# Decoder layer step with gated convolutions, memory attention and a feed-forward block

A Trainium2 kernel in raw Bass, and a series of changes to it. Each change is traced through the code, then its result is given.

The kernel gives each engine its own instruction stream and orders the streams with semaphores alone. TensorE fills four two-bank PSUM tiles `acc` in rotation; `acc_done` counts the uses it has finished, `acc_read` counts the uses that have been read, and `free(use)` holds a use back until the use four before it has been read. ScalarE and VectorE split fp32 values into a high and a low float32r part, and TensorE sums three products of these parts. In the loop over four heads TensorE makes queries, scores and outputs, ScalarE does the Exp and issues loads and stores, and VectorE does maxima, low parts, convolution taps and the sample scores. SBUF buffers sit at hand-chosen offsets and many share bytes, so each reuse must be ordered behind the last reader or writer.

## The inputs

The reference program's inputs, by name, type and shape:

~~~text
x_prompt: float32 [1, 512, 1024]
x_sample: float32 [8, 1, 1024]
mem_prompt: float32 [1, 256, 1024]
cache_mem_k: float32 [1, 8, 256, 4, 256]
cache_mem_v: float32 [1, 8, 256, 4, 256]
state_conv_a: float32 [1, 8, 2, 1024]
state_conv_b: float32 [1, 8, 30, 1024]
norm_mix: float32 [1, 1024]
w_in: float32 [1, 1024, 9216]
b_gate: float32 [1, 3072]
conv_a_w: float32 [1, 3, 1024]
w_out_a: float32 [1, 1024, 1024]
conv_b_w: float32 [1, 31, 1024]
conv_b_bias: float32 [1, 1024]
ln_b_g: float32 [1, 1024]
ln_b_b: float32 [1, 1024]
w_out_b: float32 [1, 1024, 1024]
norm_mem: float32 [1, 1024]
w_k: float32 [1, 1024, 4, 256]
w_v: float32 [1, 1024, 4, 256]
w_out_x: float32 [1, 1024, 1024]
w_o: float32 [1, 1024, 1024]
norm_ffn: float32 [1, 1024]
w_ff_gate: float32 [1, 1024, 2816]
w_ff_up: float32 [1, 1024, 2816]
w_ff_down: float32 [1, 2816, 1024]
norm_final: float32 [1024]
~~~

## The kernel

This version passes the check below. Parts that the changes do not touch are left out, as marked.

~~~python
import itertools
from contextlib import ExitStack
import numpy as np
import concourse.bass as bass
from concourse import mybir
P = 128
D = 1024
KT = D // P
TP, TS = 512, 8
TOK = TP + TS
HALF = TOK // 2
N_MEM, NH, DH = 256, 4, 256
K_A, K_B = 3, 31
D_FF = 2816
FT = D_FF // P
CW = 256
HK = KT // 2
EPS = 1e-6
BATCHES = ((0, 2), (2, 4), (4, 7))
PAD = K_B - 1
SLOT = PAD + TOK
SG = 2 + TOK
MA = 16
WARM = 16
COL_AB, COL_AC, COL_AX, COL_BV, COL_BG, COL_Q, COL_GATE = (n * D for n in range(7))
BR_A, BR_B, BR_X = range(3)
(R_CB, R_MIX, R_BG, R_CA, R_CBIAS, R_LNG, R_LNB, R_FFN, R_MEM, R_ALL) = (
    0, 31, 32, 35, 38, 39, 40, 41, 42, 43)
PAR = R_MEM * KT
C_KV, C_B, C_Q, C_CX, C_X, C_BA, C_A, C_GB, C_OB, C_WO, C_F, C_D, C_END = (
    0, 8, 16, 20, 28, 36, 40, 48, 52, 56, 60, 82, 94)
C_DMA = C_B + 2
def number_uses():
    T, n = {}, 0
    def use(name, count=1):
        nonlocal n
        T[name] = n
        n += count
# ... lines 39 to 86 left out
def decoder_step(nc, x_prompt, x_sample, mem_prompt, cache_mem_k, cache_mem_v, state_conv_a,
# ... lines 88 to 92 left out
    ALU, ACT, AX = mybir.AluOpType, mybir.ActivationFunctionType, mybir.AxisListType
    T = number_uses()
    def chunks(w):
        return w.rearrange("(k p) n -> p k n", p=P)
# ... lines 97 to 100 left out
    wfg, wfu, wfd = (chunks(w[0]) for w in (w_ff_gate, w_ff_up, w_ff_down))
    kcache, vcache = (c[0].rearrange("s m h e -> (s m) (h e)").rearrange("(p a) c -> p a c", a=MA)
                      for c in (cache_mem_k, cache_mem_v))
    kout, vout = (o[0, 0].rearrange("m h e -> m (h e)").rearrange("(t p) c -> p t c", p=P)
# ... lines 105 to 108 left out
    sc_dram = nc.dram_tensor("sc_scratch", [NH, P, MA], f32).ap()
    p_dram = nc.dram_tensor("p_scratch", [NH, P, MA], f32).ap()
    SB_ROWS = TS * PAD // 2
    base = -(-nc.sbuf_base // 32) * 32
    used = {}
    def align(off):
        return -(-off // 32) * 32
    def at(name, shape, dt, off):
        size = 4 * int(np.prod(shape[1:]))
        used[name] = off + size
        return nc.alloc_sbuf_tensor_at(name, shape, dt, offset=base + off)
    CH_B = KT * CW * 4
    o_raw, o_wh, o_wl = 0, 2 * CH_B, 4 * CH_B
    o_bh = 6 * CH_B
    ACTV = KT * TOK
    BIG = 3 * ACTV
    o_bl = o_bh + 4 * BIG
    o_ub = o_bl + 4 * BIG
    o_mg = align(o_ub + 4 * (KT + 1) * SLOT)
    o_h = o_mg + 4 * ACTV
    o_sm = o_h + 4 * ACTV
    w_raw = at("w_raw", [P, 2, KT, CW], f32, o_raw)
    w_h = at("w_h", [P, 2, KT, CW], f32r, o_wh)
    w_l = at("w_l", [P, 2, KT, CW], f32r, o_wl)
    big_h = at("big_h", [P, BIG], f32r, o_bh)
    big_l = at("big_l", [P, BIG], f32r, o_bl)
    def part(big, n, words=ACTV, inner=TOK, skip=0):
        return big[:, n * ACTV + skip:n * ACTV + skip + words].rearrange("p (k t) -> p k t", t=inner)
    xn = [part(b, 0) for b in (big_h, big_l)]
    br = [part(b, 1) for b in (big_h, big_l)]
    zb = [part(b, 2) for b in (big_h, big_l)]
    mn = [part(b, 1, KT * N_MEM, N_MEM) for b in (big_h, big_l)]
    kT = [part(b, 2, KT * N_MEM, N_MEM) for b in (big_h, big_l)]
    vM = [part(b, 2, 2 * D, D, KT * N_MEM) for b in (big_h, big_l)]
    mid = [b[:, 0:FT * TOK].rearrange("p (k t) -> p k t", t=TOK) for b in (big_h, big_l)]
    mid_f = [b[:, 0:FT * TOK] for b in (big_h, big_l)]
    o_p2h, o_p2l = o_bh + 8 * ACTV, o_bl + 8 * ACTV
    x_st = at("x_st", [P, 4, D], f32, o_bh)
    xT = at("xT", [P, KT, TOK], f32, o_bl)
    nrm_2 = at("nrm_2", [P, KT, P], f32, o_p2h)
    xs_st = at("xs_st", [TS, D], f32, o_ub)
    hsum = at("hsum", [P, TOK], f32, o_p2l + 4 * D)
    tail = 4 * FT * TOK
    rms = at("rms", [P, TOK], f32, o_bh + tail)
    sgf = at("sgf", [P, 2, TOK], f32, o_bl + tail)
    ubyb = at("ubyb", [P, KT + 1, SLOT], f32, o_ub)
    merged = at("merged", [P, KT, TOK], f32, o_mg)
    yA = at("yA", [P, KT, TOK], f32, o_h)
    sgB = at("sgB", [P, KT, TOK], f32, o_h)
    h_sb = at("h_sb", [P, KT, TOK], f32, o_h)
    stage = [at(f"stage{n}", [P, D], f32, o_ub + 4 * D * n if n < 8 else o_h + 4 * D * (n - 6))
             for n in range(10)]
    par = at("par", [P, 3, P], f32, o_h)
    kv_f = at("kv_f", [P, 2, 2, CW], f32, o_h + 4 * D)
    gm_row = at("gm_row", [KT, P], f32, o_h + 8 * D)
    q_hl = [at(f"q_{n}", [P, 2, TOK], f32r, o_h + 8 * TOK * i) for i, n in enumerate("hl")]
    pt_hl = [at(f"pt_{n}", [P, 2, TP], f32r, o_h + 16 * TOK + 8 * TP * i) for i, n in enumerate("hl")]
    k_st = at("k_st", [P, MA, DH], f32, o_mg)
    v_st = [at("v_st0", [P, MA, DH], f32, o_mg), at("v_st1", [P, MA, DH], f32, o_p2h)]
    o_acc = at("o_acc", [P, 2, 2, DH], f32, o_p2l)
    ln_sum = at("ln_sum", [P, TOK], f32, o_p2l)
    uao = at("uao", [TS + 2, D], f32, o_p2h)
    hg = [at(f"hg_{n}", [P, KT, TOK], f32r, o_ub + 4 * ACTV * i) for i, n in enumerate("hl")]
    y_st = at("y_st", [P, 4, D], f32, o_ub)
    ys_st = at("ys_st", [TS, D], f32, o_ub + 16 * D)
    gfin = at("gfin", [P, D], f32, o_ub + 20 * D)
    junk = at("junk", [P, D], f32, o_ub + 24 * D)
    o = o_sm
    sg = at("sg", [P, 2, SG], f32, o)
    p_f = at("p_f", [P, 4, N_MEM], f32, o)
    nrm_t = at("nrm_t", [P, KT, P], f32, o)
    ubo = at("ubo", [PAD + TS, D], f32, o)
    o = align(o + 8 * SG)
    qrep = at("qrep", [P, 2, DH], f32, o)
    p32 = at("p32", [NH * TS, N_MEM], f32, o)
    o += 8 * DH
    ident = at("ident", [P, P], f32, o)
    o += 4 * P
    prm = at("prm", [P, R_ALL, KT], f32, o)
    o += 4 * KT * R_ALL
    ysb = at("ysb", [P, KT, TS], f32, o)
    o += 4 * KT * TS
    ysa = at("ysa", [P, KT, TS], f32, o)
    o += 4 * KT * TS
    ua_tail = at("ua_tail", [P, KT, TS + 2], f32, o)
    o += 4 * KT * (TS + 2)
    sc = at("sc", [P, NH, MA], f32, o)
    o += 256
    pT = at("pT", [P, NH, MA], f32, o)
    o += 256
    sel = at("sel", [P, TS], f32, o)
    o += 32
    ones = at("ones", [P, 8], f32, o)
    eps = ones[:, 4:5]
    o += 32
    st = at("st", [P, 64], f32, o)
    o += 256
    ss, rs_, mx, nb, rsum, rrec = (st[:, a:b] for a, b in ((0, 8), (8, 16), (16, 20), (20, 24), (24, 28), (28, 32)))
    mx32, nb32, rsum32, rrec32 = (st[0:NH * TS, 32 + n:33 + n] for n in range(4))
    ssy, rfin, t_ = st[:, 36:51], st[:, 51:56], st[:, 56:64]
    assert base + o <= nc.sbuf_usable_end, (base + o, nc.sbuf_usable_end)
    junk_norm = at("junk_norm", [P, D], f32, o_bh + 4 * (ACTV + KT * N_MEM))
    def flat(t):
        return t[:, :, :].rearrange("p a b -> p (a b)")
    prm_f, ubyb_f, merged_f, yA_f = flat(prm), flat(ubyb), flat(merged), flat(yA)
    def param(tile, row):
        if isinstance(tile, int):
            return prm[:, row, tile:tile + 1]
        return prm_f[:, bass.ds(tile + row * KT, 1)]
    ctx = ExitStack()
    with ctx:
        acc = [ctx.enter_context(nc.psum_tensor(f"acc{n}", [P, 2, 512], f32)) for n in range(4)]
        def sem(name):
            return ctx.enter_context(nc.semaphore(name))
# ... lines 223 to 229 left out
        w_rest = [sem("w_rest0"), sem("w_rest1")]
        w_first = sem("w_first")
        row_in = [sem(f"row_in{n}") for n in range(10)]
        gm_in = sem("gm_in")
        prow_in = sem("prow_in")
        const_made = sem("const_made")
        ident_made = sem("ident_made")
        stats_clear = sem("stats_clear")
        table_loaded = sem("table_loaded")
        refined = sem("refined")
        sumsq = sem("sumsq")
        meansq = sem("meansq")
        rootsq = sem("rootsq")
        row_scaled = sem("row_scaled")
        nrm_hi = sem("nrm_hi")
        nrm_lo = sem("nrm_lo")
        kv_hi = sem("kv_hi")
        mv_hi = sem("mv_hi")
        kv_lo = sem("kv_lo")
        kv_stored = [sem("kv_stored0"), sem("kv_stored1")]
        state_sum = sem("state_sum")
        pads = sem("pads")
        b_sig = sem("b_sig")
        ubo_stored = sem("ubo_stored")
        q_hi = sem("q_hi")
        at_hi = sem("at_hi")
        at_exp = sem("at_exp")
        at_max = sem("at_max")
        at_step = sem("at_step")
        k_loaded = [sem("k_loaded0"), sem("k_loaded1")]
        v_loaded = [[sem(f"v_loaded{h}{n}") for n in range(2)] for h in range(2)]
        k_used = sem("k_used")
        sel_made = sem("sel_made")
        sc_out = sem("sc_out")
        sc_rows = sem("sc_rows")
        p_out = sem("p_out")
        p_cols = sem("p_cols")
        v_step = sem("v_step")
        ss_max = sem("ss_max")
        ss_exp = sem("ss_exp")
        ss_step = sem("ss_step")
        cv_step = sem("cv_step")
        cs_step = sem("cs_step")
        c_copied = sem("c_copied")
        u_used = sem("u_used")
        ca_step = sem("ca_step")
        v_hi = sem("v_hi")
        uao_stored = sem("uao_stored")
        x_sig = sem("x_sig")
        ba_hi = sem("ba_hi")
        ba_lo = sem("ba_lo")
# ... lines 281 to 314 left out
        def halves(use):
            return acc[use % 4][:, :, 0:HALF]
        def turn(c):
            if isinstance(c, int):
                return (c - C_DMA) // 2 + 1
            i, per_pass, offset = c
            return i * (per_pass // 2) + ((offset - C_DMA) // 2 + 1)
        def ob(n):
            return T[f"ob{n // 2}"] + n % 2
        z_tmp = [ubyb[:, KT, 0:TOK], sg[:, 0, 0:TOK]]
        def two(ap):
            return ap.rearrange("p (h t) -> p h t", h=2)
        def f(ap):
            return ap.bitcast(f32)
        @block.sync
        def _(sp):
# ... lines 331 to 338 left out
            def rows(n, src):
                count = src.shape[0]
                sp.dma_start(stage[n][0:count, :], src).then_inc(row_in[n], 16)
            def x_rows(n):
                rows(2 + n, x_prompt[0, n * P:(n + 1) * P, :])
# ... lines 344 to 362 left out
            def pairs(c0, bodies, sources):
                with sp.Fori(0, bodies) as i:
                    for j in range(4):
                        src, col = sources[j % 2]
                        load((i, 4, c0 + j), j % 2, src, i * (2 * CW) + (col + (j // 2) * CW))
# ... lines 368 to 382 left out
            for j in range(4):
                load(C_WO + j, j % 2, wo, j * CW)
            sp.dma_start(conv_b_sample[0, :, 0:PAD - 1, :], state_conv_b[0, :, 1:PAD, :]).then_inc(stored, 16)
            sp.dma_start(conv_a_sample[0, :, 0:1, :], state_conv_a[0, :, 1:2, :]).then_inc(stored, 16)
            with sp.Fori(0, FT // 2) as i:
# ... lines 388 to 393 left out
            for s in range(2):
                sp.wait_ge(kv_stored[s], 16 * 4)
            sp.wait_ge(ubo_stored, 32)
            sp.wait_ge(uao_stored, 32)
            sp.wait_ge(y_out, 16 * 5)
        @block.gpsimd
        def _(pool):
# ... lines 401 to 409 left out
            nc.gpsimd.affine_select(out=sel[:, :], in_=sel[:, :], compare_op=ALU.is_ge, fill=0.0, base=0,
                                    pattern=[[-MA, TS]], channel_multiplier=1).then_inc(sel_made, 1)
            pool.wait_ge(sel_made, 2)
            nc.gpsimd.affine_select(out=sel[:, :], in_=sel[:, :], compare_op=ALU.is_ge, fill=0.0, base=MA - 1,
                                    pattern=[[MA, TS]], channel_multiplier=-1).then_inc(sel_made, 1)
            for c in range(C_DMA):
                if c >= 2:
# ... lines 417 to 428 left out
        def _(act):
            def done(use):
                act.wait_ge(acc_done, use + 1)
            def hi_part(slot):
                for s in range(2):
                    ks = slice(s * HK, (s + 1) * HK)
                    nc.scalar.activation(w_h[:, slot, ks, :], w_raw[:, slot, ks, :], ACT.Copy).then_inc(w_hi, 1)
            def negative(slot):
                nc.scalar.activation(w_l[:, slot, :, :], w_raw[:, slot, :, :], ACT.Copy, scale=-1.0).then_inc(w_neg, 1)
# ... lines 438 to 445 left out
            def split_in_loop(i, per_body, c0, j, last_use):
                act.wait_ge(w_loaded[j % 2], i * (8 * per_body) + 16 * ((c0 + j) // 2 + 1))
                act.wait_ge(hi_used, i * per_body + (c0 + j - 1))
                hi_part(j % 2)
                done(last_use)
                negative(j % 2)
            act.wait_ge(stats_clear, 1)
            nc.scalar.activation(rfin[:, 0:1], rfin[:, 0:1], ACT.Sqrt).then_inc(table_loaded, 1)
            act.dma_start(gm_row[:, :], norm_mem.rearrange("a (k p) -> (a k) p", p=P)).then_inc(gm_in, 16)
            def parameters(w, row, count, first=0):
                src = w.rearrange("r (t p) -> (r t) p", p=P)
                a = row * KT + first
                act.dma_start(par[a % P:a % P + count, a // P, :], src[first:first + count, :]).then_inc(prow_in, 16)
# ... lines 459 to 464 left out
            def squares(n, rows):
                act.wait_ge(row_in[n], 16)
                act.wait_ge(sumsq, n)
                nc.scalar.activation(junk_norm[0:rows, :], stage[n][0:rows, :], ACT.Square,
                                     accum_out=ss[0:rows, n:n + 1]).then_inc(sumsq, 1)
            def norm_tile(use, dst, cols, rows, src=nrm_t):
                act.wait_ge(acc_read, use + 1)
                nc.scalar.activation(dst[:, :, cols], src[:, :, 0:rows], ACT.Copy).then_inc(nrm_hi, 1)
# ... lines 473 to 481 left out
            def root(batch, a, b):
                act.wait_ge(meansq, batch + 1)
                nc.scalar.activation(rs_[:, a:b], ss[:, a:b], ACT.Sqrt).then_inc(rootsq, 1)
# ... lines 485 to 507 left out
                                         ACT.Copy).then_inc(kv_hi, 1)
                if c == 1:
                    for n in (4, 5, 6):
                        squares(n, TS if n == 6 else P)
            def load_k(h, u):
                act.dma_start(k_st[:, u * TS:(u + 1) * TS, :], kcache[:, u * TS:(u + 1) * TS, h * DH:(h + 1) * DH]) \
                    .then_inc(k_loaded[u], 16)
            act.wait_ge(state_sum, 3)
            for p in range(4):
                u0 = T["b"] + 4 * p
                split(C_B + 2 * p + 1, 1, u0 - 1)
                for j in range(2):
                    done(u0 + j)
                    act.wait_ge(acc_read, u0)
                    nc.scalar.activation(two(sg[:, j, 2:SG]), halves(u0 + j), ACT.Sigmoid).then_inc(b_sig, 1)
                split(C_B + 2 * p + 2, 0, u0 + 1)
                if p >= 2:
                    load_k(0, p - 2)
            def probs_t(h):
                use = T[f"pt{h}"]
                done(use)
                nc.scalar.activation(pt_hl[0][:, :, :], acc[use % 4][:, :, :], ACT.Copy).then_inc(at_hi, 1)
            def out_t(h):
                use = T[f"o{h}"]
                done(use)
                nc.scalar.activation(br[0][:, 2 * h:2 * h + 2, 0:TP], acc[use % 4][:, :, :], ACT.Copy) \
                    .then_inc(at_hi, 1)
            for s in range(2):
                act.wait_ge(kv_stored[s], 16 * 4)
            def q_part(h, j):
                use = T[f"q{h}{j}"]
                done(use)
                if h and j == 0:
                    done(T[f"s{h - 1}"])
                nc.scalar.activation(two(q_hl[0][:, j, :]), halves(use), ACT.Copy).then_inc(q_hi, 1)
            for h in range(NH):
                split(C_Q + h + 1, (h + 1) % 2, T["b"] + 15 if h == 0 else T[f"q{h - 1}1"])
                q_part(h, 0)
                if h:
                    probs_t(h - 1)
                q_part(h, 1)
                if h == 0:
                    act.wait_ge(acc_read, T["btail"] + 1)
                    act.dma_start(conv_b_prompt[0, 0], ubo[0:PAD, :]).then_inc(ubo_stored, 16)
                    act.dma_start(conv_b_sample[0, :, PAD - 1, :], ubo[PAD:PAD + TS, :]).then_inc(ubo_stored, 16)
                if h:
                    out_t(h - 1)
                    if h > 1:
                        act.wait_ge(k_used, 2 * h - 2)
                        load_k(h - 1, 1)
                    act.wait_ge(k_used, 2 * h - 1)
                    load_k(h, 0)
                use = T[f"s{h}"]
                done(use)
                if h == 0:
                    act.wait_ge(ubo_stored, 32)
                act.wait_ge(at_max, h + 1)
                for t in range(4):
                    nc.scalar.activation(p_f[:, t, :], acc[use % 4][:, t // 2, (t % 2) * N_MEM:(t % 2 + 1) * N_MEM],
                                         ACT.Exp, bias=nb[:, t:t + 1], scale=DH ** -0.5,
                                         accum_out=rsum[:, t:t + 1]).then_inc(at_exp, 1)
            def load_v(h):
                for n in range(2):
                    act.dma_start(v_st[h % 2][:, n * TS:(n + 1) * TS, :],
                                  vcache[:, n * TS:(n + 1) * TS, h * DH:(h + 1) * DH]).then_inc(v_loaded[h % 2][n], 16)
            def c_copy(n, use):
                done(use)
                nc.scalar.activation(two(sg[:, n, 2:SG]), halves(use), ACT.Copy).then_inc(c_copied, 1)
            def sample_out(h):
                use = T[f"so{h}"]
                done(use)
                nc.scalar.activation(br[0][:, 2 * h:2 * h + 2, TP:TOK],
                                     acc[use % 4][:, 0, 0:2 * TS].rearrange("p (e s) -> p e s", e=2),
                                     ACT.Copy).then_inc(v_hi, 1)
            split(C_CX + 1, 1, T["q31"])
            probs_t(3)
            c_copy(0, T["c0"])
            act.wait_ge(k_used, 6)
            load_k(3, 1)
            c_copy(1, T["c1"])
            out_t(3)
# ... lines 589 to 591 left out
            act.wait_ge(sc_out, 16)
            act.dma_start(p32[:, :], sc_dram.rearrange("h (s q) a -> (h s) (q a)", q=MA)).then_inc(sc_rows, 16)
            load_v(0)
            act.wait_ge(ss_max, 1)
            nc.scalar.activation(p32[:, :], p32[:, :], ACT.Exp, bias=nb32, scale=DH ** -0.5,
                                 accum_out=rsum32).then_inc(ss_exp, 1)
            act.wait_ge(ss_step, 3)
            act.dma_start(p_dram.rearrange("h (s q) a -> (h s) (q a)", q=MA), p32[:, :]).then_inc(p_out, 16)
            act.wait_ge(p_out, 16)
            act.dma_start(pT[:, :, :], p_dram.rearrange("h p a -> p h a")).then_inc(p_cols, 16)
            load_v(1)
            for q in range(2, 8):
# ... lines 604 to 610 left out
                if q in (4, 5):
                    act.wait_ge(v_step, MA * (q - 3))
                    load_v(q - 2)
            for h in (2, 3):
# ... lines 615 to 645 left out
            def ln_square(k):
                act.wait_ge(ln_sub, k + 1)
                if k >= 2:
                    act.wait_ge(ln_acc, k - 1)
                nc.scalar.activation(sg[:, k % 2, 0:TOK], ubyb[:, k, 0:TOK], ACT.Square).then_inc(ln_sq, 1)
            def z_sigmoid(k):
                act.wait_ge(z_aff, k + 1)
                if k >= 2:
                    act.wait_ge(z_f, k - 1)
                nc.scalar.activation(z_tmp[k % 2], ubyb[:, k, 0:TOK], ACT.Sigmoid, bias=param(k, R_LNB)) \
                    .then_inc(z_sig, 1)
            def z_hi_part(k):
                act.wait_ge(z_f, k + 1)
                if k == 0:
                    act.wait_ge(uao_stored, 32)
                nc.scalar.activation(zb[0][:, k, :], ubyb[:, k, 0:TOK], ACT.Copy).then_inc(z_hi, 1)
# ... lines 662 to 718 left out
            def split_next(i, j, last_use):
                split_in_loop(i, 2, C_F, j, last_use)
# ... lines 721 to 724 left out
            act.wait_ge(acc_read, T["d0"])
            act.dma_start(gfin[:, :], norm_final.rearrange("(a d) -> a d", a=1).broadcast_to([P, D])) \
                .then_inc(g_in, 16)
            for c in range(C_D + 1, C_END):
# ... lines 729 to 741 left out
            for part_n, (a, b, read) in enumerate(y_cols):
# ... lines 743 to 751 left out
                if part_n == 0:
                    nc.scalar.activation(t_[:, 0:1], t_[:, 1:2], ACT.Sqrt).then_inc(table_loaded, 1)
            act.wait_ge(y_step, 2)
            nc.scalar.activation(rfin[:, :], ssy[:, 0:5], ACT.Sqrt).then_inc(y_root, 1)
            for t in range(5):
                act.wait_ge(y_step, 3 + t)
# ... lines 758 to 762 left out
        def _(dve):
            V = nc.vector
            def done(use):
                dve.wait_ge(acc_done, use + 1)
            dve.wait_ge(stats_clear, 1)
            steps = 0
            def step(ins):
                nonlocal steps
                ins.then_inc(refined, 1)
                steps += 1
                dve.wait_ge(refined, steps)
            def refine(v, root, t, r):
                step(V.reciprocal(r, root))
                step(V.tensor_tensor(t, r, r, ALU.mult))
                step(V.tensor_tensor(t, t, v, ALU.mult))
                step(V.tensor_scalar(t, t, -0.5, 1.5, ALU.mult, ALU.add))
                step(V.tensor_tensor(r, r, t, ALU.mult))
# ... lines 780 to 789 left out
            def blocks(use, rows):
                return acc[use % 4][:, :, :].rearrange("p b (k r) -> p (b k) r", r=P)[:, :, 0:rows]
# ... lines 792 to 795 left out
            def norm_gain(use, gain_row, rows, buf):
                done(use)
                V.tensor_tensor(buf[:, :, 0:rows], blocks(use, rows),
                                prm[:, gain_row, :].rearrange("p (k r) -> p k r", r=1)
                                .broadcast_to([P, KT, rows]),
                                ALU.mult).then_inc(acc_read, 1)
            def norm_lo(dst, cols, rows, buf):
# ... lines 803 to 818 left out
            def prep(c):
# ... lines 820 to 827 left out
                done(use)
                taps, row, samples = (PAD, R_CB, TS // 2) if c < 7 else (K_A - 1, R_CA, TS)
                prod = nrm_t[:, :, 0:samples * taps].rearrange("p k (s j) -> p k s j", j=taps)
                w = prm[:, row:row + taps, :].rearrange("p (s j) k -> p k s j", s=1) \
                    .broadcast_to([P, KT, samples, taps])
                if c > 5:
                    dve.wait_ge(state_sum, c - 5)
# ... lines 835 to 872 left out
            V.tensor_tensor(ysb[:, :, :], ysb[:, :, :],
                            prm[:, R_CBIAS, :].rearrange("p (k r) -> p k r", r=1).broadcast_to([P, KT, TS]), ALU.add).then_inc(state_sum, 1)
            V.memset(ubyb[:, 1:KT + 1, 0:PAD], 0.0).then_inc(pads, 1)
            def conv(tile, steps):
                y = ubyb_f[:, bass.ds(tile * SLOT, TP)]
                for k in steps:
                    if not isinstance(tile, int) or tile or k:
                        dve.wait_ge(cv_step, tile * K_B + min(k, K_B))
                    if k == K_B:
                        V.scalar_tensor_tensor(
                            ubyb_f[:, bass.ds(tile * SLOT + TP, TS)], ubyb_f[:, bass.ds(tile * SLOT + (SLOT + PAD + TP), TS)],
                            param(tile, R_CB + K_B - 1), flat(ysb)[:, bass.ds(tile * TS, TS)], ALU.mult, ALU.add) \
                            .then_inc(cs_step, 1)
                        continue
                    u = ubyb_f[:, bass.ds(tile * SLOT + (SLOT + k), TP)]
                    w = param(tile, R_CB + k)
                    if k == 0:
                        ins = V.tensor_scalar(y, u, w, param(tile, R_CBIAS), ALU.mult, ALU.add)
                    else:
                        ins = V.scalar_tensor_tensor(y, u, w, y, ALU.mult, ALU.add)
                    ins.then_inc(cv_step, 1)
            CV = K_B + 1
            Q4 = (range(0, 12), range(12, 16), range(16, 28), range(28, CV))
            dve.wait_ge(pads, 1)
            for i in range(2):
                for p in range(2):
# ... lines 899 to 903 left out
                    elif i and p == 0:
                        conv(0, range(20, K_B))
                        conv(1, range(9))
                    elif i:
                        conv(1, range(9, 29))
                    dve.wait_ge(b_sig, 4 * i + 2 * p + 2)
                    for j in range(2):
                        n = 4 * i + 2 * p + j
                        done(u0 + 2 + j)
                        V.tensor_tensor(two(ubyb[:, n + 1, PAD:SLOT]), halves(u0 + 2 + j), two(sg[:, j, 2:SG]),
                                        ALU.mult).then_inc(acc_read, 1 if j else 3)
            conv(1, range(29, K_B))
            dve.wait_ge(acc_read, T["b"] + 16)
            hi_count = 0
            def lo_part(use, dst, src, release=1):
                nonlocal hi_count
                hi_count += 1
                done(use)
                dve.wait_ge(at_hi, hi_count)
                ins = V.tensor_tensor(dst[1], src, f(dst[0]), ALU.subtract)
                if release:
                    ins.then_inc(acc_read, release)
            def q_lo(h, j):
                use = T[f"q{h}{j}"]
                done(use)
                dve.wait_ge(q_hi, 2 * h + j + 1)
                if h >= 2 and j == 0:
                    dve.wait_ge(k_used, 2 * h - 2)
                V.tensor_copy(qrep[:, h % 2, j * P:(j + 1) * P].rearrange("p (s a) -> p s a", a=MA),
                              acc[use % 4][:, 1, HALF - TS:HALF].rearrange("p (s a) -> p s a", a=1)
                              .broadcast_to([P, TS, MA]))
                V.tensor_tensor(two(q_hl[1][:, j, :]), halves(use), two(f(q_hl[0][:, j, :])),
                                ALU.subtract).then_inc(acc_read, 1)
            def probs_lo(h, release=1):
                use = T[f"pt{h}"]
                lo_part(use, [q[:, :, :] for q in pt_hl], acc[use % 4][:, :, :], release)
            def out_lo(h, release=1):
                use = T[f"o{h}"]
                lo_part(use, [b[:, 2 * h:2 * h + 2, 0:TP] for b in br], acc[use % 4][:, :, :], release)
            def query_rows(h):
                use = T[f"qr{h}"]
                done(use)
                V.tensor_copy(qrep[:, h % 2, :], acc[use % 4][:, 0, 0:DH]).then_inc(acc_read, 1)
            def sample_scores(h, u):
                dve.wait_ge(k_loaded[u], 16 * (h + 1))
                dve.wait_ge(acc_read, T[f"qr{h}"] + 1)
                for a in range(u * TS, (u + 1) * TS):
                    ins = V.scalar_tensor_tensor(k_st[:, a, :], k_st[:, a, :], 1.0, qrep[:, h % 2, :],
                                                 ALU.mult, ALU.mult, accum_out=sc[:, h, a:a + 1])
                ins.then_inc(k_used, 1)
            def score_max(h):
                use = T[f"s{h}"]
                done(use)
                scores = acc[use % 4][:, :, :].rearrange("p b (t m) -> p (b t) m", m=N_MEM)
                V.reduce_max(mx[:, :], scores, AX.X).then_inc(at_step, 1)
                dve.wait_ge(at_step, 2 * h + 1)
                V.tensor_scalar(nb[:, :], mx[:, :], -(DH ** -0.5), None, ALU.mult).then_inc(at_max, 1)
            def normalise(h, release):
                dve.wait_ge(at_exp, 4 * h + 4)
                V.reciprocal(rrec[:, :], rsum[:, :]).then_inc(at_step, 1)
                dve.wait_ge(at_step, 2 * h + 2)
                V.tensor_tensor(p_f[:, :, :], p_f[:, :, :],
                                rrec[:, :].rearrange("p (t m) -> p t m", m=1).broadcast_to([P, 4, N_MEM]),
                                ALU.mult).then_inc(acc_read, release)
            taps = (0, 14, 19, 24, 29)
            for h in range(NH):
                if h == 0:
                    conv(2, range(0, 3))
                q_lo(h, 0)
                if h:
                    probs_lo(h - 1)
                conv(2, range(taps[h], taps[h] + 3) if h else range(3, 8))
                q_lo(h, 1)
                if h == 0:
                    done(T["btail"])
                    V.tensor_copy(ubo[:, :].rearrange("p (b c) -> p b c", b=2),
                                  acc[T["btail"] % 4][0:PAD + TS, :, :]).then_inc(acc_read, 1)
                    conv(0, [K_B])
                    conv(1, [K_B])
                if h:
                    out_lo(h - 1)
                    sample_scores(h - 1, 0)
                query_rows(h)
                score_max(h)
                conv(2, range(taps[h] + 3, taps[h + 1]) if h else range(8, 11))
                normalise(h, 1)
                if h:
                    sample_scores(h - 1, 1)
                if h == 0:
                    conv(2, range(11, taps[1]))
            dve.wait_ge(c_copied, 1)
            probs_lo(3, 2)
            sample_scores(3, 0)
            dve.wait_ge(c_copied, 2)
            out_lo(3, 2)
            sample_scores(3, 1)
            V.memset(sg[:, :, 0:2], 0.0).then_inc(u_used, 1)
            conv(2, range(taps[NH], CV - 1))
            dve.wait_ge(sc_rows, 16)
            V.reduce_max(mx32, p32[:, :], AX.X).then_inc(ss_step, 1)
            dve.wait_ge(ss_step, 1)
            V.tensor_scalar(nb32, mx32, -(DH ** -0.5), None, ALU.mult).then_inc(ss_max, 1)
            conv(2, [K_B])
            dve.wait_ge(ss_exp, 1)
            V.reciprocal(rrec32, rsum32).then_inc(ss_step, 1)
            dve.wait_ge(ss_step, 2)
            V.tensor_scalar(p32[:, :], p32[:, :], rrec32, None, ALU.mult).then_inc(ss_step, 1)
            def sample_sum(h):
                dve.wait_ge(p_cols, 16)
                if h >= 2:
                    done(T[f"so{h - 2}"])
                for a in range(MA):
                    if a % TS == 0:
                        dve.wait_ge(v_loaded[h % 2][a // TS], 16 * (h // 2 + 1))
# ... lines 1018 to 1021 left out
                    else:
                        dve.wait_ge(v_step, MA * h + a - 1)
                        ins = V.scalar_tensor_tensor(o_, v, p, o_, ALU.mult, ALU.add)
                    ins.then_inc(v_step, 1)
# ... lines 1026 to 1077 left out
            def ba_lo_part(n):
                dve.wait_ge(ba_hi, n + 1)
                V.tensor_tensor(br[1][:, n, :], yA[:, n, :], f(br[0][:, n, :]), ALU.subtract).then_inc(ba_lo, 1)
# ... lines 1081 to 1117 left out
            def gates_read(n):
                dve.wait_ge(gb_sig, n + 2)
                V.memset(mx[:, n // 2:n // 2 + 1], 0.0).then_inc(acc_read, 2)
# ... lines 1121 to 1137 left out
            def affine(k):
                V.scalar_tensor_tensor(ubyb[:, k, 0:TOK], ubyb[:, k, 0:TOK], param(k, R_LNG), sg[:, 1, 0:TOK],
                                       ALU.mult, ALU.mult).then_inc(z_aff, 1)
            def z_lo_part(k):
                dve.wait_ge(z_hi, k + 1)
                V.tensor_tensor(zb[1][:, k, :], ubyb[:, k, 0:TOK], f(zb[0][:, k, :]), ALU.subtract) \
                    .then_inc(z_lo, 1)
# ... lines 1145 to 1157 left out
            def m_lo_part(n):
                dve.wait_ge(m_hi, n + 1)
                V.tensor_tensor(br[1][:, n, :], merged[:, n, :], f(br[0][:, n, :]), ALU.subtract).then_inc(m_lo, 1)
            def x_copy(n):
                use = T[f"xt{n // 2}"] + n % 2
                done(use)
                V.tensor_copy(xT[:, n, 0:TP], acc[use % 4][:, 0, :])
                V.tensor_copy(xT[:, n, TP:TOK], acc[use % 4][:, 1, 0:TS]).then_inc(acc_read, 1)
# ... lines 1166 to 1241 left out
            dve.wait_ge(y_sq, 15)
            V.tensor_reduce(rfin[:, :], ssy.rearrange("p (c t) -> p t c", c=3), AX.X, ALU.add).then_inc(y_step, 1)
            dve.wait_ge(y_step, 1)
            V.tensor_scalar(ssy[:, 0:5], rfin[:, :], 1.0 / D, EPS, ALU.mult, ALU.add).then_inc(y_step, 1)
            dve.wait_ge(y_step, 2)
            dve.wait_ge(y_root, 1)
            refine(ssy[:, 0:5], rfin[:, :], ssy[:, 5:10], rfin[:, :])
            dve.wait_ge(g_in, 16)
            for t in range(5):
                rows = P if t < 4 else TS
                y = y_st[:, t, :] if t < 4 else ys_st[:, :]
                V.scalar_tensor_tensor(y, y, rfin[0:rows, t:t + 1], gfin[0:rows, :], ALU.mult, ALU.mult) \
                    .then_inc(y_step, 1)
        @block.tensor
        def _(pe):
            M = nc.tensor
            def free(use):
                if not isinstance(use, int) or use >= 4:
                    pe.wait_ge(acc_read, use - 3)
            def flip(out, src):
                rows = src.shape[0]
                return M.transpose(out, src, ident[0:rows, 0:rows])
            def flip8(use, src, rows):
                for k in range(KT):
                    last = flip(acc[use % 4][:, k // 4, (k % 4) * P:(k % 4) * P + rows], src[0:rows, k * P:(k + 1) * P])
                last.then_inc(acc_done, 1)
            def flip8_back(use, src, cols, count):
                for k in range(KT):
                    last = flip(acc[use % 4][0:count, k // 4, (k % 4) * P:(k % 4 + 1) * P], src(k)[:, cols])
                last.then_inc(acc_done, 1)
# ... lines 1272 to 1298 left out
            def tile(slot, j, use, x, c=None):
                last = tile_hi(slot, j, use, x, first_half=c if c is None else (lambda s: 2 * c + s + 1))
                if j:
                    last.then_inc(hi_used, 1)
                return tile_lo(slot, j, use, x, loaded=c)
            def chunk(c, slot, use, static, x, ready=None):
                def halves_of(s):
                    if isinstance(c, int):
                        return c * 2 + (s + 1)
                    return c[0] * (2 * c[1]) + (2 * c[2] + s + 1)
# ... lines 1309 to 1370 left out
            prep(7)
            pe.wait_ge(nrm_lo, 7)
            def pairs(t0, c0, xs, ready=None):
                with pe.Fori(0, 2) as i:
                    for j in range(4):
                        if j == 1 and ready is not None:
                            pe.wait_ge(*ready)
                        chunk((i, 4, c0 + j), j % 2, i * 8 + (t0 + 2 * j), t0 + 2 * j, xs[j % 2])
            for j in range(8):
                chunk(C_B + j, j % 2, T["b"] + 2 * j, T["b"] + 2 * j, xn)
            def q_tile(h, j):
                use = T[f"q{h}{j}"]
                free(use)
                tile(h % 2, j, use, xn, c=None if j else C_Q + h).then_inc(acc_done, 1)
            def probs_t(h):
                use = T[f"pt{h}"]
                free(use)
                pe.wait_ge(acc_read, T[f"s{h}"] + 1)
                for t in range(4):
                    for m in range(2):
                        last = flip(acc[use % 4][:, m, t * P:(t + 1) * P], p_f[:, t, m * P:(m + 1) * P])
                last.then_inc(acc_done, 1)
            def query_rows(h):
                use = T[f"qr{h}"]
                free(use)
                pe.wait_ge(acc_read, T[f"q{h}1"] + 1)
                for j in range(2):
                    last = M.matmul(acc[use % 4][:, 0, j * P:(j + 1) * P],
                                    qrep[:, h % 2, j * P:(j + 1) * P], ident[:, :], start=True, stop=True)
                last.then_inc(acc_done, 1)
            def out_t(h):
                use = T[f"o{h}"]
                free(use)
                if h == 0:
                    pe.wait_ge(kv_lo, 4)
                pe.wait_ge(acc_read, T[f"pt{h}"] + 1)
                for e in range(2):
                    for m in range(2):
                        cols = slice(h * DH + e * P, h * DH + (e + 1) * P)
                        for n, (v, p) in enumerate(((0, 0), (0, 1), (1, 0))):
                            last = M.matmul(acc[use % 4][:, e, :], vM[v][:, m, cols], pt_hl[p][:, m, :],
                                            start=m == 0 and n == 0, stop=m == 1 and n == 2)
                last.then_inc(acc_done, 1)
            for h in range(NH):
                q_tile(h, 0)
                if h:
                    probs_t(h - 1)
                q_tile(h, 1)
                if h == 0:
                    use = T["btail"]
                    free(use)
                    pe.wait_ge(acc_read, T["b"] + 16)
                    flip8_back(use, lambda k: ubyb[:, k + 1, :], slice(SLOT - TS - PAD, SLOT), PAD + TS)
                if h:
                    out_t(h - 1)
                query_rows(h)
                use = T[f"s{h}"]
                free(use)
                for t in range(4):
                    for e in range(2):
                        for n, (q, k) in enumerate(((0, 0), (0, 1), (1, 0))):
                            last = M.matmul(acc[use % 4][:, t // 2, (t % 2) * N_MEM:(t % 2 + 1) * N_MEM],
                                            q_hl[q][:, e, t * P:(t + 1) * P], kT[k][:, 2 * h + e, :],
                                            start=e == 0 and n == 0, stop=e == 1 and n == 2)
                last.then_inc(acc_done, 1)
            free(T["c0"])
            tile(0, 0, T["c0"], xn, c=C_CX).then_inc(acc_done, 1)
            probs_t(3)
            free(T["c1"])
            tile(0, 1, T["c1"], xn).then_inc(acc_done, 1)
            out_t(3)
            def sample_out(h):
                use = T[f"so{h}"]
                free(use)
                pe.wait_ge(v_step, MA * (h + 1))
                for e in range(2):
                    for n in range(2):
                        last = M.matmul(acc[use % 4][:, 0, e * TS:(e + 1) * TS], o_acc[:, h % 2, n, e * P:(e + 1) * P],
                                        sel[:, :], start=n == 0, stop=n == 1)
                last.then_inc(acc_done, 1)
            pe.wait_ge(sel_made, 3)
            for q in range(1, 8):
                chunk(C_CX + q, q % 2, T[f"cx{q}"], T[f"cx{q}"], xn)
                if q >= 3 and q % 2:
# ... lines 1455 to 1464 left out
            def mean(use, src):
                free(use)
                for b in range(2):
                    last = M.matmul(acc[use % 4][:, b, 0:HALF], ones[:, 0:1].broadcast_to([P, P]),
                                    src[:, b * HALF:(b + 1) * HALF], start=True, stop=True)
                last.then_inc(acc_done, 1)
# ... lines 1471 to 1514 left out
                    def halves_of(s, c=c):
                        return 2 * c + s + 1
# ... lines 1517 to 1532 left out
_INS = ["x_prompt", "x_sample", "mem_prompt", "cache_mem_k", "cache_mem_v", "state_conv_a",
# ... lines 1534 to 1536 left out
_OUTS = [(1, TP, D), (TS, 1, D), (1, 1, N_MEM, NH, DH), (1, 1, N_MEM, NH, DH), (1, 1, K_A - 1, D),
         (1, 1, K_B - 1, D), (1, TS, K_A - 1, D), (1, TS, K_B - 1, D)]
def kernel(**inputs):
# ... lines 1540 to 1545 left out
    for name in _INS:
        a = _np.ascontiguousarray(inputs[name])
        arrays[f"in_{name}_dram"] = a
        args.append(nc.dram_tensor(f"in_{name}_dram", a.shape, _mybir.dt.from_np(a.dtype), kind="ExternalInput").ap())
    for i, shape in enumerate(_OUTS):
        args.append(nc.dram_tensor(f"out_{i}_dram", shape, _mybir.dt.float32, kind="ExternalOutput").ap())
# ... lines 1552 to 1555 left out
~~~

## The check

Each version is built for the chip and then run in the instruction-level simulator with its race detector on. The run must end, and the outputs must be finite and agree with the reference within bounds. A version can fail by a data race (a PSUM bank conflict among them), a semaphore race, a deadlock, NaN or inf, wrong values, a read of memory that it has not written, or a refusal by the build. The simulator fills memory that was never written with NaN and refuses most reads of bytes that still belong to an earlier tile.

## Change 1, to the kernel above

~~~diff
--- before.py
+++ after.py
@@ -142,6 +142,7 @@
     vM = [part(b, 2, 2 * D, D, KT * N_MEM) for b in (big_h, big_l)]
     mid = [b[:, 0:FT * TOK].rearrange("p (k t) -> p k t", t=TOK) for b in (big_h, big_l)]
     mid_f = [b[:, 0:FT * TOK] for b in (big_h, big_l)]
+    ubo = at("ubo", [PAD + TS, D], f32, o_bh + 4 * (ACTV + 6 * TOK))
     o_p2h, o_p2l = o_bh + 8 * ACTV, o_bl + 8 * ACTV
     x_st = at("x_st", [P, 4, D], f32, o_bh)
     xT = at("xT", [P, KT, TOK], f32, o_bl)
@@ -177,7 +178,6 @@
     sg = at("sg", [P, 2, SG], f32, o)
     p_f = at("p_f", [P, 4, N_MEM], f32, o)
     nrm_t = at("nrm_t", [P, KT, P], f32, o)
-    ubo = at("ubo", [PAD + TS, D], f32, o)
     o = align(o + 8 * SG)
     qrep = at("qrep", [P, 2, DH], f32, o)
     p32 = at("p32", [NH * TS, N_MEM], f32, o)
@@ -252,6 +252,7 @@
         b_sig = sem("b_sig")
         ubo_stored = sem("ubo_stored")
         q_hi = sem("q_hi")
+        q_rep = sem("q_rep")
         at_hi = sem("at_hi")
         at_exp = sem("at_exp")
         at_max = sem("at_max")
@@ -530,6 +531,8 @@
             def out_t(h):
                 use = T[f"o{h}"]
                 done(use)
+                if h == 3:
+                    act.wait_ge(ubo_stored, 32)
                 nc.scalar.activation(br[0][:, 2 * h:2 * h + 2, 0:TP], acc[use % 4][:, :, :], ACT.Copy) \
                     .then_inc(at_hi, 1)
             for s in range(2):
@@ -550,6 +553,7 @@
                     act.wait_ge(acc_read, T["btail"] + 1)
                     act.dma_start(conv_b_prompt[0, 0], ubo[0:PAD, :]).then_inc(ubo_stored, 16)
                     act.dma_start(conv_b_sample[0, :, PAD - 1, :], ubo[PAD:PAD + TS, :]).then_inc(ubo_stored, 16)
+                    nc.scalar.activation(rfin[:, 1:2], rfin[:, 1:2], ACT.Exp).then_inc(table_loaded, 1)
                 if h:
                     out_t(h - 1)
                     if h > 1:
@@ -559,8 +563,6 @@
                     load_k(h, 0)
                 use = T[f"s{h}"]
                 done(use)
-                if h == 0:
-                    act.wait_ge(ubo_stored, 32)
                 act.wait_ge(at_max, h + 1)
                 for t in range(4):
                     nc.scalar.activation(p_f[:, t, :], acc[use % 4][:, t // 2, (t % 2) * N_MEM:(t % 2 + 1) * N_MEM],
@@ -931,7 +933,8 @@
                     dve.wait_ge(k_used, 2 * h - 2)
                 V.tensor_copy(qrep[:, h % 2, j * P:(j + 1) * P].rearrange("p (s a) -> p s a", a=MA),
                               acc[use % 4][:, 1, HALF - TS:HALF].rearrange("p (s a) -> p s a", a=1)
-                              .broadcast_to([P, TS, MA]))
+                              .broadcast_to([P, TS, MA])).then_inc(q_rep, 1)
+                dve.wait_ge(q_hi, 2 * h + j + 1)
                 V.tensor_tensor(two(q_hl[1][:, j, :]), halves(use), two(f(q_hl[0][:, j, :])),
                                 ALU.subtract).then_inc(acc_read, 1)
             def probs_lo(h, release=1):
@@ -981,10 +984,10 @@
                     conv(0, [K_B])
                     conv(1, [K_B])
                 if h:
+                    sample_scores(h - 1, 0)
                     out_lo(h - 1)
-                    sample_scores(h - 1, 0)
+                score_max(h)
                 query_rows(h)
-                score_max(h)
                 conv(2, range(taps[h] + 3, taps[h + 1]) if h else range(8, 11))
                 normalise(h, 1)
                 if h:
@@ -1393,7 +1396,7 @@
             def query_rows(h):
                 use = T[f"qr{h}"]
                 free(use)
-                pe.wait_ge(acc_read, T[f"q{h}1"] + 1)
+                pe.wait_ge(q_rep, 2 * h + 2)
                 for j in range(2):
                     last = M.matmul(acc[use % 4][:, 0, j * P:(j + 1) * P],
                                     qrep[:, h % 2, j * P:(j + 1) * P], ident[:, :], start=True, stop=True)
@@ -1426,6 +1429,7 @@
                 query_rows(h)
                 use = T[f"s{h}"]
                 free(use)
+                pe.wait_ge(acc_read, T[f"q{h}1"] + 1)
                 for t in range(4):
                     for e in range(2):
                         for n, (q, k) in enumerate(((0, 0), (0, 1), (1, 0))):
~~~

The change moves `ubo` into `br[0]`, shifts the `ubo_stored` wait to `out_t(3)`, preloads the Exp table, adds `q_rep` and reorders Vector steps. Two things are to be checked: whether nothing else touches the bytes of `ubo` between the `btail` copy and the end of its stores, and whether `q_rep` and the moved `acc_read` wait order every PE read of `qrep` and `q_hl`.

`ubo` starts at word `ACTV + 6 * TOK` of `big_h` and holds 1024 words on 38 partitions. That is words 3120 to 4143 of `br[0]`: all of row 6 and columns 0 to 503 of row 7. `mn[0]` ends at word 2047 of that part, and `junk_norm` covers 2048 to 3071. `out_t(h)` writes rows `2 * h:2 * h + 2`, so only head 3 reaches these bytes, and it first waits `act.wait_ge(ubo_stored, 32)`, the sum of two stores of 16. `sample_out` depends on `p_cols`, whose DMA ScalarE issues after `out_t(3)`. The stores follow the copy through `act.wait_ge(acc_read, T["btail"] + 1)`.

`q_rep` rises once per copy, twice per head, so `pe.wait_ge(q_rep, 2 * h + 2)` covers both halves that `query_rows` reads. Each subtract follows its `q_hi` wait and then raises `acc_read`, so the wait for `T[f"q{h}1"] + 1` ahead of the score matmuls covers both parts of `q_hl`. Neither that wait nor `free(use)` asks for the release in VectorE's `query_rows`, so running `score_max` first closes no circle.

Verdict: it passes the check.

Result: the version passed the check.

## Change 2, on top of change 1

~~~diff
--- before.py
+++ after.py
@@ -928,7 +928,6 @@
             def q_lo(h, j):
                 use = T[f"q{h}{j}"]
                 done(use)
-                dve.wait_ge(q_hi, 2 * h + j + 1)
                 if h >= 2 and j == 0:
                     dve.wait_ge(k_used, 2 * h - 2)
                 V.tensor_copy(qrep[:, h % 2, j * P:(j + 1) * P].rearrange("p (s a) -> p s a", a=MA),
~~~

The change removes the first of the two `q_hi` waits in `q_lo`, so the copy into `qrep` follows only `done(use)` and, for later heads, `k_used`. Two things are to be checked: whether the copy needs nothing that ScalarE's `q_part` does to the same `acc` tile, and whether the remaining `q_hi` wait puts the subtract after the write of `q_hl[0]`.

The tile `acc[use % 4]` is `[P, 2, 512]` in fp32, two banks of 2048 bytes. The copy into `qrep` reads `acc[use % 4][:, 1, HALF - TS:HALF]`, columns 252 to 259 of the second bank on 128 partitions. ScalarE's `q_part` reads `halves(use)`, columns 0 to 259 of both banks on the same partitions. With the line gone the copy waits on `done(use)`, and `q_part` waits on `done(use)` too. For head 0 the condition `if h >= 2 and j == 0` skips the `k_used` wait. One rise of `acc_done` releases both engines onto the second bank.

The Trainium skill's page "PSUM — Partial Sum Buffer" states that two engines on one bank and quadrant at the same time collide, reads against reads included, and that colliding readers mostly get wrong data. The break comes at the first copy, head 0 with `j == 0`.

The other `q_hi` wait stands behind the copy. It puts the subtract after the write of `q_hl[0]` but orders nothing for the copy, and the copy's `q_rep` increment is waited on by PE, not by `q_part`.

Verdict: it fails with a data race.

Result: the version failed with a data race.

~~~text
PsumBankConflict: PSUM bank conflict (core 0): Activation READ(acc0) and the earlier DVE READ(acc0) both use PSUM bank 1, partitions 0-31, and nothing orders them: the earlier instruction is DVE instruction #147 and engine Activation is only synchronized with DVE instructions through #140. Two engines may not access one 2048-byte PSUM bank within the same 32-partition quadrant at the same time, reads included and whether or not their bytes overlap (here partitions 0-127 on DVE and 0-127 on Activation): the bank is one single-ported RAM per partition and the hardware does not arbitrate. On trn2 the NEFF runs to completion and NRT reports TRAINIUM_NC_ERROR_TYPE_PSUM_COLLISION (NRT_EXEC_COMPLETED_WITH_ERR, code 1004), a colliding read can return corrupted data and a colliding Activation or DVE write is mostly dropped; measured for every pairing of a PE write, an Activation read or write and a DVE read or write in one block, clean across quadrants and across banks. Order the two with a semaphore wait, or put them on different banks. (neuron-cc's scheduler fences such pairs, in a pass concourse does not run; Tile serializes the accesses to each PSUM bank.)
[cut]
~~~

## Change 3, on top of change 1

~~~diff
--- before.py
+++ after.py
@@ -178,6 +178,7 @@
     sg = at("sg", [P, 2, SG], f32, o)
     p_f = at("p_f", [P, 4, N_MEM], f32, o)
     nrm_t = at("nrm_t", [P, KT, P], f32, o)
+    ubo = at("ubo", [PAD + TS, D], f32, o)
     o = align(o + 8 * SG)
     qrep = at("qrep", [P, 2, DH], f32, o)
     p32 = at("p32", [NH * TS, N_MEM], f32, o)
@@ -934,7 +935,6 @@
                 V.tensor_copy(qrep[:, h % 2, j * P:(j + 1) * P].rearrange("p (s a) -> p s a", a=MA),
                               acc[use % 4][:, 1, HALF - TS:HALF].rearrange("p (s a) -> p s a", a=1)
                               .broadcast_to([P, TS, MA])).then_inc(q_rep, 1)
-                dve.wait_ge(q_hi, 2 * h + j + 1)
                 V.tensor_tensor(two(q_hl[1][:, j, :]), halves(use), two(f(q_hl[0][:, j, :])),
                                 ALU.subtract).then_inc(acc_read, 1)
             def probs_lo(h, release=1):
~~~

The change declares `ubo` a second time, at the address of `sg`, `p_f` and `nrm_t`, and drops the second `q_hi` wait in `q_lo`. Two things are to be checked: whether the subtract in `q_lo` still follows the write of `q_hl[0]`, and whether both stores have finished reading `ubo` before anything else writes those bytes, the Exp into `p_f` included.

In `q_lo` the first `dve.wait_ge(q_hi, 2 * h + j + 1)` stands ahead of the copy with the same count as the removed line. VectorE's queue is strict FIFO, so the subtract stays behind ScalarE's write of `q_hl[0]`.

The second `ubo = at(...)` rebinds the name, so the `btail` copy and both stores now use offset `o`, where `p_f` begins as well. Both hold 1024 words per partition, and they share partitions 0 to 37. In head 0 ScalarE issues the two stores, each worth 16 on `ubo_stored`, and moves on without their completion. It runs the one-column Exp on `rfin`, then waits `done(use)` for the scores and `act.wait_ge(at_max, h + 1)`. `score_max(0)` raises `at_max` from the score tile alone and knows nothing of the stores.

The first softmax Exp then writes `p_f[:, 0, :]`, words 0 to 255 of the rows that the store of `ubo[0:PAD, :]` reads. ScalarE's wait on `ubo_stored` sits under `if h == 3`, three heads later. Read and write are unordered, and the stored state can receive exponentials.

Verdict: it fails with a data race.

Result: the version failed with a data race.

~~~text
RaceCondition: Single-core race (core 0)
WRITE(p_f_97) without proper synchronization with prior op READ(ubo_99) that updates ubo_stored to 16, but this WRITE only waited on ubo_stored >= 0. The prior op is SDMA packets on HWDGE queue of Activation (qActDynamicHW) engines 0,1,2,3,4,5,6,7,8,9,10,11,12,13,14 (#20 on engine 0).
Prior Instruction I-760 : ACT DMACopy wait:S[acc_read]>=43 out=[dt.float32@out_5_dram_set:[[1024, 30], [1, 1024]]] in=[dt.float32@ubo_99_set:[[1024, 30], [1, 1024]]] queue=qActDynamicHW mode=Copy oob_is_err=True cce_op=AluOpType.bypass single_packet=False ant_dge_precooked=True  update:S[ubo_stored]+=16
[cut]
~~~

## Change 4, on top of change 1

~~~diff
--- before.py
+++ after.py
@@ -531,8 +531,6 @@
             def out_t(h):
                 use = T[f"o{h}"]
                 done(use)
-                if h == 3:
-                    act.wait_ge(ubo_stored, 32)
                 nc.scalar.activation(br[0][:, 2 * h:2 * h + 2, 0:TP], acc[use % 4][:, :, :], ACT.Copy) \
                     .then_inc(at_hi, 1)
             for s in range(2):
@@ -934,7 +932,6 @@
                 V.tensor_copy(qrep[:, h % 2, j * P:(j + 1) * P].rearrange("p (s a) -> p s a", a=MA),
                               acc[use % 4][:, 1, HALF - TS:HALF].rearrange("p (s a) -> p s a", a=1)
                               .broadcast_to([P, TS, MA])).then_inc(q_rep, 1)
-                dve.wait_ge(q_hi, 2 * h + j + 1)
                 V.tensor_tensor(two(q_hl[1][:, j, :]), halves(use), two(f(q_hl[0][:, j, :])),
                                 ALU.subtract).then_inc(acc_read, 1)
             def probs_lo(h, release=1):
~~~

The change removes the `ubo_stored` wait from `out_t(3)` and the second `q_hi` wait from `q_lo`. Two things are to be checked: whether both stores out of `ubo` are known to have finished before `out_t(3)` writes `br[0][:, 6:8, 0:TP]`, and whether the subtract in `q_lo` still follows the write of `q_hl[0]`.

ScalarE issues the two stores in head 0. They take 30 and 8 rows, which split over 15 and 8 SDMA engines, the lowest-numbered ones. Each `load_k` goes out on the same queue with 128 partitions, so it uses all 16 engines. Before `out_t(3)` ScalarE passes `act.wait_ge(k_used, 6)`. The sixth increment ends `sample_scores(2, 1)`, which waited for `k_loaded[1]` to reach `16 * (h + 1)` = 48, the full count of three loads. The third is `load_k(2, 1)`, issued in head 3, behind both stores.

The Trainium skill's page "DMA: Bandwidth & Descriptors" states that within one queue of one engine a completed later descriptor means that an earlier one has finished reading. All 16 engines completed the later load, so every engine that read `ubo` has finished reading it before `out_t(3)` writes `br[0][:, 6:8, 0:TP]`.

In `q_lo` the wait `dve.wait_ge(q_hi, 2 * h + j + 1)` still precedes the copy. The subtract comes behind it on VectorE's strict FIFO queue, so it follows the write of `q_hl[0]`.

Verdict: it passes the check.

Result: the version passed the check.

## Change 5, on top of change 1

~~~diff
--- before.py
+++ after.py
@@ -934,7 +934,6 @@
                 V.tensor_copy(qrep[:, h % 2, j * P:(j + 1) * P].rearrange("p (s a) -> p s a", a=MA),
                               acc[use % 4][:, 1, HALF - TS:HALF].rearrange("p (s a) -> p s a", a=1)
                               .broadcast_to([P, TS, MA])).then_inc(q_rep, 1)
-                dve.wait_ge(q_hi, 2 * h + j + 1)
                 V.tensor_tensor(two(q_hl[1][:, j, :]), halves(use), two(f(q_hl[0][:, j, :])),
                                 ALU.subtract).then_inc(acc_read, 1)
             def probs_lo(h, release=1):
@@ -1396,7 +1395,7 @@
             def query_rows(h):
                 use = T[f"qr{h}"]
                 free(use)
-                pe.wait_ge(q_rep, 2 * h + 2)
+                pe.wait_ge(acc_read, T[f"q{h}1"] + 1)
                 for j in range(2):
                     last = M.matmul(acc[use % 4][:, 0, j * P:(j + 1) * P],
                                     qrep[:, h % 2, j * P:(j + 1) * P], ident[:, :], start=True, stop=True)
@@ -1429,7 +1428,6 @@
                 query_rows(h)
                 use = T[f"s{h}"]
                 free(use)
-                pe.wait_ge(acc_read, T[f"q{h}1"] + 1)
                 for t in range(4):
                     for e in range(2):
                         for n, (q, k) in enumerate(((0, 0), (0, 1), (1, 0))):
~~~

The change drops the second `q_hi` wait in `q_lo`, and PE's `query_rows` waits on `acc_read` instead of `q_rep`, with the same wait removed before the score matmuls. Two things are to be checked: whether the `acc_read` count reached in `query_rows` implies that both halves of `qrep` are written, and whether it also orders the score matmuls after the writes of `q_hl`.

VectorE runs copy and subtract for `j == 0`, then copy and subtract for `j == 1`. Only the subtracts raise `acc_read`. `q_lo(h, 0)`, `probs_lo(h - 1)` (from head 1 on) and `q_lo(h, 1)` add 1 each, in the order in which PE fills those tiles, so `T[f"q{h}1"] + 1` is reached by the second subtract. The Trainium skill's page "PSUM — Partial Sum Buffer" states that VectorE's queue is strict FIFO and that an engine-attached increment fires on completion. Both copies stand ahead of that subtract, so both halves of `qrep[:, h % 2, :]` are written when `query_rows` reads them.

The same count includes both subtracts, which makes `q_hl[1]` complete. Each subtract has the remaining `dve.wait_ge(q_hi, 2 * h + j + 1)` ahead of its copy, so the `2 * h + 2` ScalarE writes of `q_hl[0]` are complete too. The score matmuls follow `query_rows` in PE's stream, and that page says MATMULs start in program order, so one wait holds for both. To reach that count VectorE and ScalarE need from PE no tile after `q_tile(h, 1)`, which is already issued, so no circle arises.

Verdict: it passes the check.

Result: the version passed the check.

## Change 6, on top of change 1

~~~diff
--- before.py
+++ after.py
@@ -553,7 +553,6 @@
                     act.wait_ge(acc_read, T["btail"] + 1)
                     act.dma_start(conv_b_prompt[0, 0], ubo[0:PAD, :]).then_inc(ubo_stored, 16)
                     act.dma_start(conv_b_sample[0, :, PAD - 1, :], ubo[PAD:PAD + TS, :]).then_inc(ubo_stored, 16)
-                    nc.scalar.activation(rfin[:, 1:2], rfin[:, 1:2], ACT.Exp).then_inc(table_loaded, 1)
                 if h:
                     out_t(h - 1)
                     if h > 1:
@@ -934,7 +933,6 @@
                 V.tensor_copy(qrep[:, h % 2, j * P:(j + 1) * P].rearrange("p (s a) -> p s a", a=MA),
                               acc[use % 4][:, 1, HALF - TS:HALF].rearrange("p (s a) -> p s a", a=1)
                               .broadcast_to([P, TS, MA])).then_inc(q_rep, 1)
-                dve.wait_ge(q_hi, 2 * h + j + 1)
                 V.tensor_tensor(two(q_hl[1][:, j, :]), halves(use), two(f(q_hl[0][:, j, :])),
                                 ALU.subtract).then_inc(acc_read, 1)
             def probs_lo(h, release=1):
~~~

The change removes the one-column Exp on `rfin[:, 1:2]` with its `table_loaded` increment, and the second `q_hi` wait in `q_lo`. Two things are to be checked: whether no wait on `table_loaded` and no reader of `rfin` needs the removed instruction, and whether the subtract in `q_lo` still follows the write of `q_hl[0]`.

The removed Exp works in place on `rfin[:, 1:2]` and adds one to `table_loaded`. The kernel printed above raises that semaphore after a Sqrt on `rfin[:, 0:1]` and after a Sqrt into `t_[:, 0:1]`. The Exp came with the version this change starts from, whose diff adds no wait on `table_loaded`, so every wait is written for the raises that stay. The value left in column 1 is lost in any case: `V.tensor_reduce(rfin[:, :], ...)` writes all five columns from `ssy`, columns 36 to 50 of `st`, before the next `V.tensor_scalar` reads `rfin`. The first softmax Exp still has its table, since the build places a load before each activation that needs one. The preload changed only when that load happened.

In `q_lo` the two `q_hi` waits ask for the same count, `2 * h + j + 1`. The one that stays is ahead of the copy, and the subtract is behind the copy on VectorE's strict FIFO queue. ScalarE's `q_part` raises `q_hi` when its write of `q_hl[0]` completes, so the subtract reads finished data.

Verdict: it passes the check.

Result: the version passed the check.
